# A change to a kernel

A Trainium2 kernel in Tile for eight cores. Each change is traced through the code before it is run; then its result is given, and at the end why.

## The inputs

From the reference program:

~~~python
D_MODEL = 1024
BATCH = 1
SEQ = 1024
DEPTH = 1
D_MIX = D_MODEL
D_PLE = 256
DA = D_MIX // 2
HA = 4
DA_V = DA // HA
DA_QK = DA_V // 2
DB = D_MIX - DA
HB = 16
DB_H = DB // HB
D_IN = 3 * DA + 3 * DB
GRID_W = 64
WIN_R = 8
WIN_C = 16
Q_COLS = 16
K_COLS = 32
ROPE_THETA = 10000.0
EPS = 1e-6
Q_BLOCK = 128
NEG = -1e30
N_GROUPS = 4
EXPERTS_PER_GROUP = 8
N_EXPERTS = N_GROUPS * EXPERTS_PER_GROUP
TOP_K = 2
D_EXPERT = 512
MOE_BLOCK = 128
kernel_name = 'hybrid_diffattn_natten_hmoe_encoder'
_drawn_inputs = setup_float32
def setup_float32(seed: int = 0) -> dict:
    key = jax.random.key(0)
    ks = jax.random.split(key, 25)
    f = jnp.float32
    def nrm(k, shape, scale):
        return jax.random.normal(k, shape, f) * scale
    return {
        'x': nrm(ks[0], (BATCH, SEQ, D_MODEL), 1.0),
        'p': nrm(ks[1], (DEPTH, BATCH, SEQ, D_PLE), 1.0),
        'g_mix': 1.0 + nrm(ks[2], (DEPTH, D_MODEL), 0.02),
        'w_in': nrm(ks[3], (DEPTH, D_MODEL, D_IN), D_MODEL ** -0.5),
        'g_qa': 1.0 + nrm(ks[4], (DEPTH, DA_QK), 0.02),
        'g_ka': 1.0 + nrm(ks[5], (DEPTH, DA_QK), 0.02),
        'lam_q1': nrm(ks[6], (DEPTH, DA_QK), 0.1),
        'lam_k1': nrm(ks[7], (DEPTH, DA_QK), 0.1),
        'lam_q2': nrm(ks[8], (DEPTH, DA_QK), 0.1),
        'lam_k2': nrm(ks[9], (DEPTH, DA_QK), 0.1),
        'g_sub': 1.0 + nrm(ks[10], (DEPTH, DA_V), 0.02),
        'g_qb': 1.0 + nrm(ks[11], (DEPTH, DB_H), 0.02),
        'g_kb': 1.0 + nrm(ks[12], (DEPTH, DB_H), 0.02),
        'rpb': nrm(ks[13], (DEPTH, HB, 2 * WIN_R - 1, 2 * WIN_C - 1), 0.1),
        'w_out': nrm(ks[14], (DEPTH, D_MIX, D_MODEL), D_MIX ** -0.5),
        'g_ffn': 1.0 + nrm(ks[15], (DEPTH, D_MODEL), 0.02),
        'w_rg': nrm(ks[16], (DEPTH, D_MODEL, N_GROUPS), D_MODEL ** -0.5),
        'w_re': nrm(ks[17], (DEPTH, D_MODEL, N_EXPERTS), D_MODEL ** -0.5),
        'w1': nrm(ks[18], (DEPTH, N_EXPERTS, D_MODEL, D_EXPERT), D_MODEL ** -0.5),
        'w3': nrm(ks[19], (DEPTH, N_EXPERTS, D_MODEL, D_EXPERT), D_MODEL ** -0.5),
        'w2': nrm(ks[20], (DEPTH, N_EXPERTS, D_EXPERT, D_MODEL), D_EXPERT ** -0.5),
        'g_plg': 1.0 + nrm(ks[21], (DEPTH, D_MODEL), 0.02),
        'w_plg': nrm(ks[22], (DEPTH, D_MODEL, D_MODEL), D_MODEL ** -0.5),
        'w_ple': nrm(ks[23], (DEPTH, D_PLE, D_MODEL), D_PLE ** -0.5),
        'g_ple': 1.0 + nrm(ks[24], (DEPTH, D_MODEL), 0.02),
    }
def setup_float32(seed=0):
    import zlib
    import numpy as np
    out = dict(_drawn_inputs(seed))
    spreads = {}
    factors = {'g_qa': 2.833,
     'g_ka': 2.73,
     'lam_q1': 2.759,
     'lam_k2': 6.179,
     'g_sub': 3.119,
     'g_qb': 8.0,
     'g_kb': 8.0,
     'rpb': 3.666,
     'g_ffn': 2.73,
     'g_plg': 26.718,
     'g_ple': 25.192}
    for name, (base, spread) in spreads.items():
        noise = np.random.default_rng([zlib.crc32(name.encode()), seed]).standard_normal(out[name].shape)
        drawn = base * np.exp(spread * noise) if base else spread * noise
        out[name] = __import__('jax').numpy.asarray(drawn.astype(out[name].dtype))
    for name, factor in factors.items():
        out[name] = (out[name] * factor).astype(out[name].dtype)
    return out
def setup_inputs():
    return {k: jnp.asarray(v).astype(jnp.bfloat16) for k, v in setup_float32(0).items()}
~~~

## The kernel

This version passes the check below. Parts that the changes do not touch are left out, as marked.

~~~python
import numpy as np
import concourse.bass as bass
import concourse.tile as tile
from concourse import mybir
from concourse.libnrt import PhysicalAddress, get_dma_mask_from_physical, logical_to_physical_core_id
from concourse.kernels.custom_comms import mesh
from concourse.kernels.custom_comms.operand import DstId, remote_transfer
F32, F16, BF16 = mybir.dt.float32, mybir.dt.float16, mybir.dt.bfloat16
U32, I32 = mybir.dt.uint32, mybir.dt.int32
ACT = mybir.ActivationFunctionType
ALU = mybir.AluOpType
AX = mybir.AxisListType
GROUP = [list(range(8))]
EPS = 1e-6
NEG = -1e30
LAM_INIT = 0.2
def input_shard_spec():
    ax = ("core_a", "core_b", "hbm")
    return {
        "w1": (None, ax, None, None),
        "w3": (None, ax, None, None),
        "w2": (None, ax, None, None),
    }
def consts():
    inv = 10000.0 ** (-np.arange(0, 64, 2, dtype=np.float32) / np.float32(64))
    ang = np.arange(1024, dtype=np.float32)[:, None] * inv[None, :].astype(np.float32)
    cos, sin = np.cos(ang), np.sin(ang)
    rope = np.concatenate([cos, cos, -sin, sin], axis=1).astype(np.float32)
    rope = rope.reshape(8, 128, 128).transpose(1, 0, 2).copy()
    e = np.zeros((32, 64, 64), np.float32)
    kc = np.arange(64)[:, None]
    qc = np.arange(64)[None, :]
    cs = np.clip(qc - 8, 0, 48)
    valid = (kc >= cs) & (kc < cs + 16)
    for d in range(31):
        e[d] = ((kc - qc + 15) == d) & valid
    e[31] = np.where(valid, 0.0, NEG)
    import ml_dtypes
    e2 = np.concatenate([e, e], axis=0).reshape(64, 4096).astype(ml_dtypes.bfloat16)
    ident = np.eye(128, dtype=np.float32)
    tri = np.triu(np.ones((128, 128), np.float32))
    return rope, e2, ident, tri
def exchange(tc, tcc, sem, src_of, dst_of, ranks):
    for arm in tc.SwitchCoreId([mybir.EngineType.Pool]):
        me = arm.logical % 8
        base = arm.logical - me
        ps = arm.pa.phys
        to = [(r, logical_to_physical_core_id(base + r, arm.node_id_4, trn_type="TRN2")) for r in ranks]
        to.sort(key=lambda t: bin(get_dma_mask_from_physical(ps, t[1])).count("1"))
        taken, transfers = 0, []
        for r, pd in to:
            free = get_dma_mask_from_physical(ps, pd) & ~taken
            mine = [e for e in range(16) if free >> e & 1]
            mask = sum(1 << e for e in mine[:2 if len(ranks) == 8 else 8])
            taken |= mask
            pa = PhysicalAddress.from_phys(pd)
            transfers.append(remote_transfer(dst_ids=[DstId(rid=pa.rid, pnc=pa.pnc)], dma_engine_mask=mask,
                                             remote_sem=sem.sem, src=src_of(r), dst=dst_of(me)))
        tcc.remote_dma_fused(transfers)
def kernel(tc, ins, outs):
    nc = tc.nc
    rope_np, e2_np, ident_np, tri_np = consts()
    import ml_dtypes
    rope_d = nc.inline_tensor(rope_np, name="c_rope")
    e2_d = nc.inline_tensor(e2_np, name="c_e2")
    id32_d = nc.inline_tensor(ident_np, name="c_id32")
    id16_d = nc.inline_tensor(ident_np.astype(np.float16), name="c_id16")
    idb_d = nc.inline_tensor(ident_np.astype(ml_dtypes.bfloat16), name="c_idb")
    tri_d = nc.inline_tensor(np.concatenate([tri_np, np.ones((128, 128))], 1).astype(np.float16), name="c_tri")
    out = outs[0]
    import contextlib
    with tc.sbuf_pool(name="keep", bufs=1) as keep, contextlib.ExitStack() as stack, \
            tc.psum_pool(name="psA", bufs=3) as psA, tc.psum_pool(name="psB", bufs=2) as psB:
        def bankA(dt=F32):
            return psA.tile([128, 1024 if dt == F32 else 2048], dt, name="A")
        def bankB(dt=F32):
            return psB.tile([128, 512 if dt == F32 else 1024], dt, name="B")
        pid = nc.partition_id()
        midc = tc.sbuf_pool(name="mid", bufs=1, side="right")
        mid = midc.__enter__()
        zt = mid.tile([128, 3, 512], BF16, name="zt")
        sendD = mid.tile([128, 8, 128], F32, name="sendD")
        sendN = mid.tile([128, 8, 64], F32, name="sendN")
        recvD = mid.tile([128, 8, 128], F32, name="recvD")
        recvN = mid.tile([128, 8, 64], F32, name="recvN")
        id16 = keep.tile([128, 128], F16, name="id16")
        idb = keep.tile([128, 128], BF16, name="idb")
        id32 = keep.tile([128, 128], F32, name="id32")
        epsc = keep.tile([128, 1], F32, name="epsc")
        nc.vector.memset(epsc[:], EPS)
        nc.gpsimd.memset(zt[:], 0.0)
        nc.gpsimd.dma_start(out=idb[:], in_=idb_d[:, :])
        nc.gpsimd.dma_start(out=id16[:], in_=id16_d[:, :])
        nc.gpsimd.dma_start(out=id32[:], in_=id32_d[:, :])
        nc.scalar.preload_act_table_set("natural_log_exp_and_others")
        wout = mid.tile([128, 8, 1024], BF16, name="wout")
        W1 = [keep.tile([128, 8, 512], BF16, name=f"W1_{e}") for e in range(4)]
        W3 = []
        pleh = keep.tile([128, 1024], F32, name="pleh")
        xown = mid.tile([128, 1024], BF16, name="xown")
        gffn = keep.tile([128, 1024], BF16, name="gffn")
        gplg = keep.tile([128, 1024], BF16, name="gplg")
        gsub = keep.tile([128, 128], F32, name="gsub")
        wr = keep.tile([128, 8, 36], F32, name="wr")
        gl8 = keep.tile([128, 8], F32, name="gl8")
        iota32 = keep.tile([128, 32], F32, name="iota32")
        iotaX = keep.tile([128, 128, 8], F16, name="iotaX")
        mhalf = keep.tile([128, 1], F32, name="mhalf")
        tokid = keep.tile([128, 8], F32, name="tokid")
        trash = keep.tile([128, 1], F32, name="trash")
        tri = keep.tile([128, 256], F16, name="tri")
        lamt = keep.tile([128, 8], F32, name="lamt")
        xf_all = nc.dram_tensor("xf_all", [1024, 1024], F16)
        acc = [nc.dram_tensor(f"acc{j}", [1152, 512], BF16) for j in range(2)]
        gple = mid.tile([128, 1024], BF16, name="gple")
        pown = mid.tile([128, 256], BF16, name="pown")
        wple = mid.tile([128, 2, 1024], BF16, name="wple")
        gs = mid.tile([128, 128], BF16, name="gs")
        wrb = mid.tile([128, 8, 36], BF16, name="wrb")
        lv = mid.tile([128, 4, 64], BF16, name="lv")
        lpr = mid.tile([128, 2, 64], F32, name="lpr")
        def loads():
            nc.sync.dma_start(out=wrb[:, :, 0:4], in_=ins["w_rg"][0].rearrange("(k p) c -> p k c", p=128))
            nc.sync.dma_start(out=wrb[:, :, 4:36], in_=ins["w_re"][0].rearrange("(k p) c -> p k c", p=128))
            for j, nm in enumerate(["lam_q1", "lam_k1", "lam_q2", "lam_k2"]):
                nc.sync.dma_start(out=lv[:, j, :], in_=ins[nm][0:1, :].partition_broadcast(128))
            nc.sync.dma_start(out=gs[:], in_=ins["g_sub"][0:1, :].partition_broadcast(128))
            nc.sync.dma_start(out=tri[:], in_=tri_d[:, :])
            nc.sync.dma_start(out=xown[:], in_=ins["x"][0, bass.ds(pid * 128, 128), :])
            nc.sync.dma_start(out=pown[:], in_=ins["p"][0, 0, bass.ds(pid * 128, 128), :])
            nc.sync.dma_start(out=wple[:], in_=ins["w_ple"][0].rearrange("(k p) c -> p k c", p=128))
            nc.sync.dma_start(out=gple[:], in_=ins["g_ple"][0:1, :].partition_broadcast(128))
            nc.sync.dma_start(out=gffn[:], in_=ins["g_ffn"][0:1, :].partition_broadcast(128))
            nc.sync.dma_start(out=gplg[:], in_=ins["g_plg"][0:1, :].partition_broadcast(128))
            nc.sync.dma_start(out=wout[:], in_=ins["w_out"][0].rearrange("(k p) c -> p k c", p=128))
            for e in range(4):
                nc.sync.dma_start(out=W1[e][:], in_=ins["w1"][0, e].rearrange("(k p) f -> p k f", p=128))
            for j in range(2):
                for r in range(0, 9, 3):
                    nc.sync.dma_start(out=acc[j][r * 128:r * 128 + 384, :].rearrange("(r p) f -> p r f", p=128), in_=zt[:])
        def embedding():
            nc.gpsimd.tensor_scalar(out=gsub[:], in0=gs[:], scalar1=1.0 - LAM_INIT, scalar2=None, op0=ALU.mult)
            nc.gpsimd.tensor_copy(out=wr[:], in_=wrb[:])
            nc.gpsimd.iota(iota32[:], pattern=[[1, 32]], base=0, channel_multiplier=0, allow_small_or_imprecise_dtypes=True)
            nc.gpsimd.memset(mhalf[:], -0.5)
            nc.gpsimd.iota(iotaX[:], pattern=[[1, 128], [0, 8]], base=0, channel_multiplier=0, allow_small_or_imprecise_dtypes=True)
            nc.gpsimd.iota(tokid[:], pattern=[[128, 8]], base=0, channel_multiplier=1, allow_small_or_imprecise_dtypes=True)
            nc.gpsimd.iota(trash[:], pattern=[[0, 1]], base=1024, channel_multiplier=1, allow_small_or_imprecise_dtypes=True)
            for j in range(2):
                nc.gpsimd.tensor_tensor(out=lpr[:, j, :], in0=lv[:, 2 * j, :], in1=lv[:, 2 * j + 1, :], op=ALU.mult)
            nc.vector.memset(gl8[:], -1.0e30)
            nc.vector.tensor_reduce(out=lamt[:, 0:2], in_=lpr[:], axis=AX.X, op=ALU.add)
            nc.scalar.activation(out=lamt[:, 2:4], in_=lamt[:, 0:2], func=ACT.Exp)
            nc.vector.tensor_tensor(out=lamt[:, 4:5], in0=lamt[:, 3:4], in1=lamt[:, 2:3], op=ALU.subtract)
            nc.vector.tensor_scalar(out=lamt[:, 5:6], in0=lamt[:, 4:5], scalar1=-LAM_INIT, scalar2=None, op0=ALU.add)
            pT = mid.tile([128, 2, 128], BF16, name="pT")
            ps = bankB(BF16)
            for k in range(2):
                nc.tensor.transpose(ps[:, k * 128:k * 128 + 128], pown[:, k * 128:k * 128 + 128], idb[:])
            nc.vector.tensor_copy(out=pT[:].rearrange("p k c -> p (k c)"), in_=ps[:, 0:256])
            pp = bankA()
            for k in range(2):
                for hf in range(2):
                    nc.tensor.matmul(pp[:, hf * 512:hf * 512 + 512], lhsT=pT[:, k, :], rhs=wple[:, k, hf * 512:hf * 512 + 512],
                                     start=k == 0, stop=k == 1)
            nc.scalar.activation(out=pleh[:], in_=pp[:], func=ACT.Square, accum_out=lamt[:, 6:7])
            nc.scalar.activation(out=lamt[:, 6:7], in_=lamt[:, 6:7], func=ACT.Ln, scale=1.0 / 1024, bias=epsc[:])
            nc.scalar.activation(out=lamt[:, 7:8], in_=lamt[:, 6:7], func=ACT.Exp, scale=-0.5)
            nc.vector.tensor_scalar(out=lamt[:, 7:8], in0=lamt[:, 7:8], scalar1=0.5, scalar2=None, op0=ALU.mult)
            nc.vector.scalar_tensor_tensor(out=pleh[:], in0=pp[:], scalar=lamt[:, 7:8], in1=gple[:], op0=ALU.mult, op1=ALU.mult)
        nlam = lamt[:, 5:6]
        with tc.sbuf_pool(name="att", bufs=1, side="right") as att:
            T1 = att.tile([128, 2, 1024], F16, name="T1")
            T2 = att.tile([65, 2, 1024], F16, name="T2")
            TN = att.tile([97, 4, 1024], F16, name="TN")
            VD = att.tile([128, 8, 258], F16, name="VD")
            VN = att.tile([128, 8, 2, 34], F16, name="VN")
            TQ = att.tile([128, 2, 12, 2, 64], BF16, name="TQ")
            ohl = mid.tile([128, 2, 1024], F16, name="ohl")
            oT = mid.tile([128, 2, 8, 128], F16, name="oT")
            oA = mid.tile([128, 4, 128], F32, name="oA")
            osq = mid.tile([128, 4, 128], F32, name="osq")
            mneg = att.tile([128, 3, 8], F16, name="mneg")
            mf = att.tile([128, 2, 8], F32, name="mf")
            lo = [0, 0, 0, 1, 2, 3, 4, 4]
            hi = [3, 3, 4, 5, 6, 7, 7, 7]
            def tq_block(i, kt):
                return (kt - i) + (9 if 2 <= i <= 5 else 3)
            pairs = []
            for kt in range(8):
                il = [i for i in range(8) if lo[i] <= kt <= hi[i]]
                pairs.append((il[0], il[-1]))
            off = [0]
            for a, z in pairs:
                off.append(off[-1] + (z - a + 1) * 128)
            ntr = att.tile([128, 640], BF16, name="ntr")
            def nat_max(h, i):
                S = bankA()
                n = (hi[i] - lo[i] + 1) * 128
                for a in range(0, n, 512):
                    z = min(n, a + 512)
                    nc.tensor.matmul(S[:, a:z], lhsT=TN[0:96, h, i * 128:i * 128 + 128],
                                     rhs=TN[0:96, 2 + h, lo[i] * 128 + a:lo[i] * 128 + z], start=True, stop=True)
                b0 = tq_block(i, lo[i])
                nc.vector.tensor_tensor_reduce(
                    out=ntr[:, 0:n], in0=S[:, 0:n],
                    in1=TQ[:, h, b0:b0 + hi[i] - lo[i] + 1].rearrange("p b a k -> p (b a k)"),
                    scale=1.0, scalar=-3.0e38, op0=ALU.add, op1=ALU.max, accum_out=mf[:, h, i:i + 1])
            def nat_mrow(h, hf):
                hs = slice(hf * 4, hf * 4 + 4)
                nc.vector.tensor_scalar(out=mneg[:, 1 + h, hs], in0=mf[:, h, hs], scalar1=-1.0, scalar2=None, op0=ALU.mult)
                mb = bankB()
                for i in range(4):
                    nc.tensor.matmul(mb[96:97, i * 128:i * 128 + 128], lhsT=mneg[:, 1 + h, hf * 4 + i:hf * 4 + i + 1],
                                     rhs=id16[:], start=True, stop=True, tile_position=(0, 96))
                nc.vector.tensor_copy(out=TN[96:97, h, hf * 512:hf * 512 + 512], in_=mb[96:97, :])
            def nat_score(h, kt):
                a, z = pairs[kt]
                n = (z - a + 1) * 128
                S = bankA()
                for c in range(0, n, 512):
                    e = min(n, c + 512)
                    nc.tensor.matmul(S[:, c:e], lhsT=TN[:, 2 + h, kt * 128:kt * 128 + 128],
                                     rhs=TN[:, h, a * 128 + c:a * 128 + e], start=True, stop=False)
                    for i in range(a + c // 128, a + e // 128):
                        nc.tensor.matmul(S[:, (i - a) * 128:(i - a + 1) * 128],
                                         lhsT=TQ[:, h, tq_block(i, kt)].rearrange("p a k -> p (a k)"),
                                         rhs=idb[:], start=False, stop=i == a + e // 128 - 1)
                nc.scalar.activation(out=PN[:, h, off[kt]:off[kt] + n], in_=S[:, 0:n], func=ACT.Exp)
            def nat_pv(i):
                O = bankB()
                Ov = O[:, 0:68].rearrange("p (h d) -> p h d", h=2)
                for h in range(2):
                    for kt in range(lo[i], hi[i] + 1):
                        c = off[kt] + (i - pairs[kt][0]) * 128
                        nc.tensor.matmul(Ov[:, h, 0:33], lhsT=PN[:, h, c:c + 128], rhs=VN[:, kt, h, 0:33],
                                         start=kt == lo[i], stop=kt == hi[i])
                rc = smw.tile([128, 2], F32, name="rcn")
                nc.vector.reciprocal(out=rc[:], in_=Ov[:, :, 32])
                nc.vector.tensor_tensor(out=sendN[:, i, :].rearrange("p (h d) -> p h d", h=2), in0=Ov[:, :, 0:32],
                                        in1=rc[:].unsqueeze(2).to_broadcast([128, 2, 32]), op=ALU.mult)
            def dif_max(i):
                S = bankA()
                for hf in range(2):
                    nc.tensor.matmul(S[:, hf * 512:hf * 512 + 512], lhsT=T1[:, 0, i * 128:i * 128 + 128],
                                     rhs=T1[:, 1, hf * 512:hf * 512 + 512], start=True, stop=True)
                nc.vector.tensor_reduce(out=mneg[:, 0, i:i + 1], in_=S[:], axis=AX.X, op=ALU.max, negate=True)
            def dif_mrow(hf):
                mb = bankB()
                for i in range(4):
                    nc.tensor.matmul(mb[64:65, i * 128:i * 128 + 128], lhsT=mneg[:, 0, hf * 4 + i:hf * 4 + i + 1],
                                     rhs=id16[:], start=True, stop=True)
                nc.vector.tensor_copy(out=T2[64:65, 0, hf * 512:hf * 512 + 512], in_=mb[64:65, :])
            def dif_score(kt):
                S = bankA()
                for hf in range(2):
                    o = S[:, hf * 512:hf * 512 + 512]
                    nc.tensor.matmul(o, lhsT=T1[:, 1, kt * 128:kt * 128 + 128], rhs=T1[:, 0, hf * 512:hf * 512 + 512],
                                     start=True, stop=False)
                    nc.tensor.matmul(o, lhsT=T2[:, 1, kt * 128:kt * 128 + 128], rhs=T2[:, 0, hf * 512:hf * 512 + 512],
                                     start=False, stop=True)
                nc.scalar.activation(out=PT[:, kt, :], in_=S[:], func=ACT.Exp)
            def dif_pv(i):
                O = bankB()
                for kt in range(8):
                    lt = PT[:, kt, i * 128:i * 128 + 128]
                    nc.tensor.matmul(O[:, 0:129], lhsT=lt, rhs=VD[:, kt, 0:129], start=kt == 0, stop=False)
                    nc.tensor.matmul(O[:, 0:128], lhsT=lt, rhs=VD[:, kt, 130:258], start=False, stop=kt == 7)
                rc = smw.tile([128, 1], F32, name="rc")
                nc.vector.reciprocal(out=rc[:], in_=O[:, 128:129])
                nc.scalar.activation(out=sendD[:, i, :], in_=O[:, 0:128], func=ACT.Copy, scale=rc[:])
            with tc.sbuf_pool(name="pr", bufs=1, side="right") as pr, tc.sbuf_pool(name="prw", bufs=2, side="right") as prw:
                gm = pr.tile([128, 8], BF16, name="gm")
                gm32 = pr.tile([128, 8], F32, name="gm32")
                wraw = pr.tile([128, 8, 448], BF16, name="wraw")
                whi = pr.tile([128, 8, 448], F16, name="whi")
                wlo = pr.tile([128, 8, 384], F16, name="wlo")
                xT = pr.tile([128, 8, 1024], BF16, name="xT")
# ... lines 279 to 284 left out
                for kh in range(2):
                    c0 = 0
                    for n, (o, w) in enumerate(offs):
                        engs[n % 2].dma_start(out=wraw[:, kh * 4:kh * 4 + 4, c0:c0 + w],
                                              in_=w_in[:, kh * 4:kh * 4 + 4, bass.ds(o, w)])
                        c0 += w
                    for t in range(kh, 8 if kh else 1):
                        nc.sync.dma_start_transpose(out=xT[:, :, t * 128:(t + 1) * 128],
                                                    in_=ins["x"][0, t * 128:(t + 1) * 128, :])
                rp = pr.tile([30, 2, 32], BF16, name="rp")
# ... lines 295 to 298 left out
                e2 = pr.tile([64, 64, 64], BF16, name="e2")
                nc.scalar.dma_start(out=e2[:].rearrange("p a b -> p (a b)"), in_=e2_d[:, :])
                gains = pr.tile([128, 2, 64], BF16, name="gains")
                for j, nm in enumerate(["g_qa", "g_ka"]):
                    nc.scalar.dma_start(out=gains[:, j, :], in_=ins[nm][0:1, :].partition_broadcast(128))
                gnb = pr.tile([128, 2, 32], BF16, name="gnb")
                for j, nm in enumerate(["g_qb", "g_kb"]):
                    nc.scalar.dma_start(out=gnb[:, j, :], in_=ins[nm][0:1, :].partition_broadcast(128))
                rope = pr.tile([128, 8, 128], F32, name="rope")
                nc.scalar.dma_start(out=rope[:], in_=rope_d[:, :, :])
                loads()
                gn = pr.tile([128, 4, 32], F32, name="gn")
# ... lines 311 to 313 left out
                g32 = pr.tile([128, 2, 64], F32, name="g32")
                for j, s in enumerate([0.125, 1.0]):
                    nc.gpsimd.tensor_scalar(out=g32[:, j, :], in0=gains[:, j, :], scalar1=s, scalar2=None, op0=ALU.mult)
                Ct = pr.tile([128, 8, 2, 64], F32, name="Ct")
                St = pr.tile([128, 8, 2, 64], F32, name="St")
# ... lines 319 to 325 left out
                cst6 = pr.tile([128, 6], F32, name="cst6")
                nc.vector.memset(cst6[:, 0:2], 1.0 / 64)
                nc.vector.memset(cst6[:, 2:6], 1.0 / 32)
                ones = pr.tile([128, 1], BF16, name="ones")
# ... lines 330 to 334 left out
                rpT = pr.tile([64, 30], BF16, name="rpT")
                ps = bankB(BF16)
                nc.tensor.transpose(ps[0:64, 0:30], rp[:].rearrange("p a b -> p (a b)"), idb[0:30, 0:30])
                nc.vector.tensor_copy(out=rpT[:], in_=ps[0:64, 0:30])
                rpv = rpT[:].rearrange("p (h r) -> p h r", h=2)
                for half in range(2):
# ... lines 341 to 362 left out
                def project(b):
                    pp = bankA()
                    ppv = pp[:].rearrange("p (t c) -> p t c", t=2)
                    xs = pr.tile([128, 8, 256], BF16, name="xs")
# ... lines 367 to 378 left out
                def post(b, ppv):
                    sm = prw.tile([128, 64], F32, name="sm")
# ... lines 381 to 389 left out
                    sq = prw.tile([128, 2, 256], F32, name="sq")
# ... lines 391 to 406 left out
                    nq = prw.tile([128, 2, 2, 64], F32, name="nq")
                    nc.vector.tensor_tensor(out=nq[:], in0=ppv[:, :, 0:128].rearrange("p t (g d) -> p t g d", d=64),
                                            in1=f6[:, :, 0:2].unsqueeze(3).to_broadcast([128, 2, 2, 64]), op=ALU.mult)
                    nn = prw.tile([128, 2, 4, 32], F32, name="nn")
                    nc.vector.tensor_tensor(out=nn[:], in0=ppv[:, :, 128:256].rearrange("p t (g d) -> p t g d", d=32),
                                            in1=f6[:, :, 2:6].unsqueeze(3).to_broadcast([128, 2, 4, 32]), op=ALU.mult)
                    ra = prw.tile([128, 2, 2, 64], F32, name="ra")
                    rb = prw.tile([128, 2, 2, 64], F32, name="rb")
# ... lines 415 to 420 left out
                    st = prw.tile([128, 2, 704], F16, name="st")
# ... lines 422 to 434 left out
                    return st
                def turn(b, st):
                    tp = bankA(F16)
                    tpv = tp[:].rearrange("p (s t c) -> p s t c", s=8, t=2)
                    for t in range(2):
                        for s, (a, w) in enumerate([(0, 128), (128, 128), (0, 64), (256, 64), (320, 96), (416, 96), (512, 96), (608, 96)]):
                            nc.tensor.transpose(tpv[0:w, s, t, :], st[:, t, a:a + w], id16[:])
                    cs = slice(b * 256, b * 256 + 256)
                    tq = tp[:].rearrange("p (s c) -> p s c", s=8)
                    nc.vector.tensor_copy(out=T1[:, :, cs], in_=tq[:, 0:2, :])
                    nc.scalar.copy(out=T2[0:64, :, cs], in_=tq[0:64, 2:4, :])
                    nc.scalar.copy(out=TN[0:96, :, cs], in_=tq[0:96, 4:8, :])
                pps = [project(0), project(1)]
                for b in range(4):
                    st = post(b, pps[b])
                    if b < 2:
                        pps.append(project(b + 2))
                    turn(b, st)
                    for i in [[], [0, 1], [2, 3], [4, 5, 6, 7]][b]:
# ... lines 454 to 456 left out
            for e in range(4):
                W3.append(late1.tile([128, 8, 512], BF16, name=f"W3_{e}"))
                nc.sync.dma_start(out=W3[e][:], in_=ins["w3"][0, e].rearrange("(k p) f -> p k f", p=128))
            W2 = [late1.tile([128, 4, 1024], BF16, name=f"W2_{e}") for e in range(1)]
            for e in range(1):
                nc.sync.dma_start(out=W2[e][:], in_=ins["w2"][0, e].rearrange("(k p) f -> p k f", p=128))
            with tc.sbuf_pool(name="sm", bufs=1, side="right", reuse_waits="tile") as smp, tc.sbuf_pool(name="smw", bufs=2, side="right", reuse_waits="tile") as smw:
                PT = smp.tile([128, 8, 1024], F16, name="PT")
                PN = smp.tile([128, 2, off[-1]], F16, name="PN")
# ... lines 466 to 483 left out
        st1 = own.tile([128, 32], F32, name="st1")
        hp = bankA()
        def o_half(n):
            f = slice(n * 512, n * 512 + 512)
            nh = 8 if n else 4
            src = recvN[:] if n else oA[:]
            hi_, lo_ = [ohl[:, l, f].rearrange("p (h d) -> p h d", h=nh) for l in range(2)]
            nc.scalar.copy(out=hi_, in_=src)
            nc.vector.tensor_tensor(out=lo_, in0=src, in1=hi_, op=ALU.subtract)
            tp = bankB(F16)
            tpv = tp[:].rearrange("p (l k c) -> p l k c", l=2, k=4)
            for l in range(2):
                for k in range(4):
                    nc.tensor.transpose(tpv[:, l, k, :], ohl[:, l, n * 512 + k * 128:n * 512 + k * 128 + 128], id16[:])
                (nc.vector.tensor_copy if l else nc.scalar.copy)(out=oT[:, l, n * 4:n * 4 + 4], in_=tpv[:, l])
            for hf in range(2):
                for l in range(2):
# ... lines 501 to 512 left out
        nc.scalar.activation(out=st1[:, 8:12], in_=st1[:, 4:8], func=ACT.Exp, scale=-0.5)
        nc.gpsimd.tensor_tensor(out=oA[:], in0=oA[:], in1=gsub[:].unsqueeze(1).to_broadcast([128, 4, 128]), op=ALU.mult)
        nc.vector.tensor_tensor(out=oA[:], in0=oA[:], in1=st1[:, 8:12].unsqueeze(2).to_broadcast([128, 4, 128]), op=ALU.mult)
        o_half(0)
        wplg = own.tile([128, 8, 1024], BF16, name="wplg")
        for e in range(1, 4):
            W2.append(own.tile([128, 4, 1024], BF16, name=f"W2_{e}"))
            nc.sync.dma_start(out=W2[e][:], in_=ins["w2"][0, e].rearrange("(k p) f -> p k f", p=128))
        nc.sync.dma_start(out=wplg[:], in_=ins["w_plg"][0].rearrange("(k p) c -> p k c", p=128))
        h = own.tile([128, 1024], F32, name="h")
        for hf in range(2):
            cs = slice(hf * 512, hf * 512 + 512)
            nc.vector.tensor_tensor(out=h[:, cs], in0=hp[:, cs], in1=xown[:, cs], op=ALU.add)
        scr = own.tile([128, 1024], F32, name="scr")
        nc.scalar.activation(out=scr[:], in_=h[:], func=ACT.Square, accum_out=st1[:, 12:13])
        nc.scalar.activation(out=st1[:, 13:14], in_=st1[:, 12:13], func=ACT.Ln, scale=1.0 / 1024, bias=epsc[:])
        nc.scalar.activation(out=st1[:, 14:15], in_=st1[:, 13:14], func=ACT.Exp, scale=-0.5)
        xf = own.tile([128, 1024], F32, name="xf", tag="xf")
        nc.vector.scalar_tensor_tensor(out=xf[:], in0=h[:], scalar=st1[:, 14:15], in1=gffn[:], op0=ALU.mult, op1=ALU.mult)
        xf16 = own.tile([128, 1024], F16, name="xf16", tag="xf16")
        nc.scalar.copy(out=xf16[:], in_=xf[:])
        mesh.tile_mesh_einops_device(tc, xf_all[:, :], xf16[:], repeat="R p f -> S (R p) f", replica_groups=GROUP, stream="x")
        xfT = own.tile([128, 8, 128], F32, name="xfT", tag="xfT")
        tp = bankA()
        for k in range(8):
            nc.tensor.transpose(tp[:, k * 128:k * 128 + 128], xf[:, k * 128:k * 128 + 128], id32[:])
        nc.vector.tensor_copy(out=xfT[:, 0:4], in_=tp[:, 0:512].rearrange("p (k c) -> p k c", k=4))
        nc.scalar.copy(out=xfT[:, 4:8], in_=tp[:, 512:1024].rearrange("p (k c) -> p k c", k=4))
        lp = bankB()
        for k in range(8):
            nc.tensor.matmul(lp[:, 0:36], lhsT=xfT[:, k, :], rhs=wr[:, k, :], start=k == 0, stop=k == 7)
        lg = own.tile([128, 32], F32, name="lg")
        nc.vector.tensor_copy(out=gl8[:, 0:4], in_=lp[:, 0:4])
        g8 = own.tile([128, 8], F32, name="g8")
        gi = own.tile([128, 8], U32, name="gi")
        nc.vector.max(out=g8[:], in_=gl8[:])
        nc.vector.max_index(out=gi[:], in_max=g8[:], in_values=gl8[:])
        gif = own.tile([128, 16], F32, name="gif")
        nc.vector.tensor_copy(out=gif[:, 0:1], in_=gi[:, 0:1])
        nc.vector.tensor_scalar(out=gif[:, 1:2], in0=g8[:, 0:1], scalar1=-1.0, scalar2=None, op0=ALU.mult)
        oh4 = own.tile([128, 4], F32, name="oh4")
        nc.vector.tensor_scalar(out=oh4[:], in0=iota32[:, 0:4], scalar1=gif[:, 0:1], scalar2=-1.0e30, op0=ALU.not_equal, op1=ALU.mult)
        nc.vector.tensor_tensor(out=lg[:].rearrange("p (g e) -> p g e", g=4), in0=lp[:, 4:36].rearrange("p (g e) -> p g e", g=4),
                                in1=oh4[:].unsqueeze(2).to_broadcast([128, 4, 8]), op=ALU.add)
        eg = own.tile([128, 4], F32, name="eg")
        nc.scalar.activation(out=eg[:], in_=gl8[:, 0:4], func=ACT.Exp, bias=gif[:, 1:2], accum_out=gif[:, 2:3])
        e8 = own.tile([128, 8], F32, name="e8")
        ei = own.tile([128, 8], U32, name="ei")
        nc.vector.max(out=e8[:], in_=lg[:])
        nc.vector.max_index(out=ei[:], in_max=e8[:], in_values=lg[:])
        nc.vector.tensor_copy(out=gif[:, 4:6], in_=ei[:, 0:2])
        nc.vector.tensor_tensor(out=gif[:, 6:7], in0=e8[:, 1:2], in1=e8[:, 0:1], op=ALU.subtract)
        nc.scalar.activation(out=gif[:, 7:8], in_=gif[:, 6:7], func=ACT.Exp)
        nc.vector.scalar_tensor_tensor(out=gif[:, 8:9], in0=gif[:, 7:8], scalar=1.0, in1=gif[:, 2:3], op0=ALU.add, op1=ALU.mult)
        nc.vector.reciprocal(out=gif[:, 9:10], in_=gif[:, 8:9])
        nc.vector.tensor_tensor(out=gif[:, 10:11], in0=gif[:, 7:8], in1=gif[:, 9:10], op=ALU.mult)
        G1 = own.tile([128, 32], F32, name="G1")
        G2 = own.tile([128, 32], F32, name="G2")
        nc.vector.tensor_scalar(out=G1[:], in0=iota32[:], scalar1=gif[:, 4:5], scalar2=gif[:, 9:10], op0=ALU.is_equal, op1=ALU.mult)
        nc.vector.tensor_scalar(out=G2[:], in0=iota32[:], scalar1=gif[:, 5:6], scalar2=gif[:, 10:11], op0=ALU.is_equal, op1=ALU.mult)
        nc.vector.tensor_tensor(out=G1[:], in0=G1[:], in1=G2[:], op=ALU.add)
        gp = bankB()
        nc.tensor.transpose(gp[0:32, 0:128], G1[:], id32[:])
        GT = own.tile([32, 128], F32, name="GT")
        nc.vector.tensor_copy(out=GT[:], in_=gp[0:32, 0:128])
        GR = own.tile([4, 8, 128], F32, name="GR")
        mesh.tile_mesh_einops_device(tc, GR[:], GT[:], rearrange="R (S e) t -> S e R t", replica_groups=GROUP, stream="g")
        midc.__exit__(None, None, None)
        Gs = own.tile([128, 8, 4], F32, name="Gs")
        gp = bankB()
        for t in range(8):
            nc.tensor.transpose(gp[:, t * 4:t * 4 + 4], GR[:, t, :], id32[0:4, 0:4])
        M = own.tile([128, 8, 4], F16, name="M")
        nc.vector.tensor_scalar(out=M[:].rearrange("p t e -> p (t e)"), in0=gp[:, 0:32], scalar1=0.0, scalar2=None, op0=ALU.is_gt)
        nc.vector.tensor_copy(out=Gs[:].rearrange("p t e -> p (t e)"), in_=gp[:, 0:32])
        cp = bankB()
        cpv = cp[:, 0:32].rearrange("p (t e) -> p t e", e=4)
        nc.tensor.matmul(cpv, lhsT=tri[:, 0:128], rhs=M[:], start=True, stop=False)
        for t in range(7):
            nc.tensor.matmul(cpv[:, t + 1:8], lhsT=tri[:, 128:256], rhs=M[:, t, :].unsqueeze(1).to_broadcast([128, 7 - t, 4]),
                             start=False, stop=t == 6)
        for t in range(8):
            nc.tensor.matmul(cp[:, 32:36], lhsT=tri[:, 128:256], rhs=M[:, t, :], start=t == 0, stop=t == 7)
        slot = own.tile([128, 8, 4], F32, name="slot")
        slot16 = own.tile([128, 4, 8], F16, name="slot16")
        nc.vector.tensor_tensor(out=slot[:], in0=cpv, in1=M[:], op=ALU.mult)
        nc.vector.tensor_scalar(out=slot16[:].rearrange("p e t -> p t e"), in0=slot[:], scalar1=-1.0, scalar2=None, op0=ALU.add)
        TW = own.tile([128, 8, 4, 4], F16, name="TW")
        nc.gpsimd.memset(TW[:], 1.0)
        nc.gpsimd.tensor_copy(out=TW[:, :, :, 0], in_=tokid[:].unsqueeze(2).to_broadcast([128, 8, 4]))
        nc.gpsimd.tensor_copy(out=TW[:, :, :, 1], in_=Gs[:])
        cmax = own.tile([128, 1], F32, name="cmax")
        cmaxi = own.tile([128, 1], I32, name="cmaxi")
        cp36 = own.tile([128, 4], F32, name="cp36")
        fin = stack.enter_context(tc.sbuf_pool(name="fin", bufs=1, side="right", reuse_waits="tile"))
        recvY = [fin.tile([128, 8, 512], BF16, name=f"recvY{j}") for j in range(2)]
        og = [fin.tile([128, 8, 512], BF16, name=f"og{j}") for j in range(2)]
        last = contextlib.ExitStack()
        tcc = last.enter_context(tc.collective(replica_groups=GROUP, shared_outs=[t[:] for t in recvY + og], sems=4, stream="y"))
        with tc.sbuf_pool(name="ex", bufs=1, side="right") as ex, tc.sbuf_pool(name="exw", bufs=2, side="right") as exw:
            info = ex.tile([128, 4, 4], F32, name="info")
            idg = ex.tile([128, 4], U32, name="idg")
            ids = ex.tile([128, 4], U32, name="ids")
            inv = ex.tile([128, 4], F32, name="inv")
            def dispatch(e):
                OH = exw.tile([128, 128, 8], F16, name="OH")
                nc.vector.tensor_tensor(out=OH[:], in0=iotaX[:], in1=slot16[:, e, :].unsqueeze(1).to_broadcast([128, 128, 8]),
                                        op=ALU.is_equal)
                ip = bankB()
                for t in range(8):
                    nc.tensor.matmul(ip[:, 0:4], lhsT=OH[:, :, t], rhs=TW[:, t, e, :], start=t == 0, stop=t == 7)
                nc.vector.tensor_copy(out=idg[:, e:e + 1], in_=ip[:, 0:1])
                XG = ex.tile([128, 1024], F16, name=f"XG{e}")
                nc.gpsimd.indirect_dma_start(out=XG[:], out_offset=None, in_=xf_all[:, :],
                                             in_offset=bass.IndirectOffsetOnAxis(ap=idg[:, e:e + 1], axis=0))
                nc.vector.tensor_copy(out=info[:, e, :], in_=ip[:, 0:4])
                nc.vector.tensor_scalar(out=inv[:, e:e + 1], in0=info[:, e, 2:3], scalar1=-1.0, scalar2=1.0, op0=ALU.mult, op1=ALU.add)
                nc.vector.scalar_tensor_tensor(out=ids[:, e:e + 1], in0=inv[:, e:e + 1], scalar=trash[:], in1=info[:, e, 0:1],
                                               op0=ALU.mult, op1=ALU.add)
                return XG
            def hidden(e, XG):
                tp = bankA(F16)
                for k in range(8):
                    nc.tensor.transpose(tp[:, k * 128:k * 128 + 128], XG[:, k * 128:k * 128 + 128], id16[:])
                XT = exw.tile([128, 8, 128], F16, name="XT")
                nc.vector.tensor_copy(out=XT[:].rearrange("p k c -> p (k c)"), in_=tp[:, 0:1024])
                hT = exw.tile([128, 512], F16, name="hT")
                hs = exw.tile([128, 512], F32, name="hs")
                h13 = bankA()
                for j, W in enumerate([W1, W3]):
                    for f in range(4):
                        for k in range(8):
                            nc.tensor.matmul(h13[:, j * 512 + f * 128:j * 512 + f * 128 + 128],
                                             lhsT=W[e][:, k, f * 128:f * 128 + 128], rhs=XT[:, k, :], start=k == 0, stop=k == 7)
                    if j == 0:
                        nc.scalar.activation(out=hs[:], in_=h13[:, 0:512], func=ACT.Silu)
                nc.vector.tensor_tensor(out=hT[:], in0=hs[:], in1=h13[:, 512:1024], op=ALU.mult)
                return hT
            def output(e, hT):
                for hf in range(2):
                    yp = bankB()
                    for f in range(4):
                        nc.tensor.matmul(yp[:], lhsT=hT[:, f * 128:f * 128 + 128], rhs=W2[e][:, f, hf * 512:hf * 512 + 512],
                                         start=f == 0, stop=f == 3)
                    ys = exw.tile([128, 512], BF16, name="ys")
                    if hf:
                        nc.vector.tensor_scalar(out=ys[:], in0=yp[:], scalar1=info[:, e, 1:2], scalar2=None, op0=ALU.mult)
                    else:
                        nc.scalar.activation(out=ys[:], in_=yp[:], func=ACT.Copy, scale=info[:, e, 1:2])
                    nc.gpsimd.indirect_dma_start(out=acc[hf][:, :], out_offset=bass.IndirectOffsetOnAxis(ap=ids[:, e:e + 1], axis=0),
                                                 in_=ys[:], in_offset=None, compute_op=ALU.add)
            def expert_round():
                XG = [dispatch(e) for e in range(4)]
                prev = None
                for e in range(4):
                    hT = hidden(e, XG[e])
                    if prev is not None:
                        output(e - 1, prev)
                    prev = hT
                output(3, prev)
            expert_round()
            nc.vector.tensor_copy(out=cp36[:], in_=cp[:, 32:36])
            nc.vector.tensor_reduce(out=cmax[:], in_=cp36[:], axis=AX.X, op=ALU.max)
            nc.vector.tensor_copy(out=cmaxi[:], in_=cmax[:])
            cnt = nc.values_load(cmaxi[0:1, 0:1], min_val=0, max_val=1024)
            with tc.If(cnt > 128):
                with tc.For_i(0, 7, 1):
                    nc.vector.tensor_scalar(out=slot16[:], in0=slot16[:], scalar1=-128.0, scalar2=None, op0=ALU.add)
                    expert_round()
        for hf in range(2):
            exchange(tc, tcc, tcc.sems[hf], lambda r: acc[hf][r * 128:r * 128 + 128, :],
                     lambda me: recvY[hf][:, me, :], range(8))
        hg = own.tile([128, 1024], F16, name="hg", tag="xf16")
        hgT = own.tile([128, 8, 128], F16, name="hgT", tag="xfT")
        zp = bankA()
        for hf in range(2):
            cs = slice(hf * 512, hf * 512 + 512)
            tcc.wait_inc(tcc.sems[hf], 16, acquire=[recvY[hf][:]])
            mp = bankB()
            for r in range(8):
                nc.tensor.matmul(mp[:], lhsT=idb[:], rhs=recvY[hf][:, r, :], start=r == 0, stop=r == 7)
            nc.vector.tensor_tensor(out=h[:, cs], in0=h[:, cs], in1=mp[:], op=ALU.add)
            nc.scalar.activation(out=scr[:, cs], in_=h[:, cs], func=ACT.Square, accum_out=st1[:, 16 + hf:17 + hf])
            nc.vector.tensor_tensor(out=hg[:, cs], in0=h[:, cs], in1=gplg[:, cs], op=ALU.mult)
            tp = bankB(F16)
            for k in range(4):
                nc.tensor.transpose(tp[:, k * 128:k * 128 + 128], hg[:, hf * 512 + k * 128:hf * 512 + k * 128 + 128], id16[:])
            nc.vector.tensor_copy(out=hgT[:, hf * 4:hf * 4 + 4].rearrange("p k c -> p (k c)"), in_=tp[:, 0:512])
            for zf in range(2):
                for k in range(hf * 4, hf * 4 + 4):
                    nc.tensor.matmul(zp[:, zf * 512:zf * 512 + 512], lhsT=hgT[:, k, :], rhs=wplg[:, k, zf * 512:zf * 512 + 512],
                                     start=k == 0, stop=k == 7)
        nc.vector.tensor_tensor(out=st1[:, 18:19], in0=st1[:, 16:17], in1=st1[:, 17:18], op=ALU.add)
        nc.vector.tensor_scalar(out=st1[:, 19:20], in0=st1[:, 18:19], scalar1=1.0 / 1024, scalar2=EPS, op0=ALU.mult, op1=ALU.add)
        nc.gpsimd.tensor_tensor(out=st1[:, 20:21], in0=st1[:, 19:20], in1=mhalf[:], op=ALU.pow)
        nc.vector.tensor_scalar(out=st1[:, 21:22], in0=st1[:, 20:21], scalar1=0.5, scalar2=None, op0=ALU.mult)
        ob = own.tile([128, 1024], BF16, name="ob")
        for hf in range(2):
            cs = slice(hf * 512, hf * 512 + 512)
            nc.scalar.activation(out=scr[:, cs], in_=zp[:, cs], func=ACT.Tanh, scale=st1[:, 21:22])
            nc.vector.scalar_tensor_tensor(out=scr[:, cs], in0=scr[:, cs], scalar=1.0, in1=pleh[:, cs], op0=ALU.add, op1=ALU.mult)
            nc.vector.tensor_tensor(out=ob[:, cs], in0=scr[:, cs], in1=h[:, cs], op=ALU.add)
        for hf in range(2):
            exchange(tc, tcc, tcc.sems[2 + hf], lambda r: ob[:, hf * 512:hf * 512 + 512], lambda me: og[hf][:, me, :], [0])
        with tc.If(pid == 0):
            for hf in range(2):
                tcc.wait_inc(tcc.sems[2 + hf], 64, acquire=[og[hf][:]])
                for r in range(0, 8, 4):
                    (nc.sync if r else nc.scalar).dma_start(
                        out=out[0, r * 128:r * 128 + 512, hf * 512:hf * 512 + 512].rearrange("(r p) f -> p r f", p=128),
                        in_=og[hf][:, r:r + 4, :])
        last.close()
~~~

## The check

Each version is built for the chip and then run in the instruction-level simulator with its race detector on. The run must end, and the outputs must be finite and agree with the reference within bounds. A version can fail by a data race, a semaphore race, a deadlock, NaN or inf, wrong values, a read of memory that it has not written, or a refusal by the build. The simulator fills memory that was never written with NaN and refuses most reads of bytes that still belong to an earlier tile. Tile gives a tile its slot at its first write; tiles of one tag take their slots in the order in which the code first writes them, while other ready work may be reordered; a deadlock over slots is found when the kernel is built. The race detector takes semaphore waits and drains, with what follows from them, as order. Queue order serves between TensorE's matmuls and transposes, except in the row-tile case below; on another engine it does not order a compute instruction's write after an earlier compute instruction's read, whatever the distance. It also counts as data races, when nothing orders them, two engines on one PSUM bank and 32-partition quadrant, reads included; two matmuls from different row tiles of one tiling mode into one bank and quadrant; and two Pool instructions in which different Q7 cores both read or both write the same 16 partitions, the cores being counted from each operand's start partition. A wait on an engine's compute instruction covers its earlier compute instructions. Most reads of SBUF or PSUM bytes last written under another tensor's name are refused, padding included.

## Change 1, to the kernel above

~~~diff
--- before.py
+++ after.py
@@ -2,9 +2,7 @@
 import concourse.bass as bass
 import concourse.tile as tile
 from concourse import mybir
-from concourse.libnrt import PhysicalAddress, get_dma_mask_from_physical, logical_to_physical_core_id
 from concourse.kernels.custom_comms import mesh
-from concourse.kernels.custom_comms.operand import DstId, remote_transfer
 F32, F16, BF16 = mybir.dt.float32, mybir.dt.float16, mybir.dt.bfloat16
 U32, I32 = mybir.dt.uint32, mybir.dt.int32
 ACT = mybir.ActivationFunctionType
@@ -40,23 +38,6 @@
     ident = np.eye(128, dtype=np.float32)
     tri = np.triu(np.ones((128, 128), np.float32))
     return rope, e2, ident, tri
-def exchange(tc, tcc, sem, src_of, dst_of, ranks):
-    for arm in tc.SwitchCoreId([mybir.EngineType.Pool]):
-        me = arm.logical % 8
-        base = arm.logical - me
-        ps = arm.pa.phys
-        to = [(r, logical_to_physical_core_id(base + r, arm.node_id_4, trn_type="TRN2")) for r in ranks]
-        to.sort(key=lambda t: bin(get_dma_mask_from_physical(ps, t[1])).count("1"))
-        taken, transfers = 0, []
-        for r, pd in to:
-            free = get_dma_mask_from_physical(ps, pd) & ~taken
-            mine = [e for e in range(16) if free >> e & 1]
-            mask = sum(1 << e for e in mine[:2 if len(ranks) == 8 else 8])
-            taken |= mask
-            pa = PhysicalAddress.from_phys(pd)
-            transfers.append(remote_transfer(dst_ids=[DstId(rid=pa.rid, pnc=pa.pnc)], dma_engine_mask=mask,
-                                             remote_sem=sem.sem, src=src_of(r), dst=dst_of(me)))
-        tcc.remote_dma_fused(transfers)
 def kernel(tc, ins, outs):
     nc = tc.nc
     rope_np, e2_np, ident_np, tri_np = consts()
@@ -680,8 +661,8 @@
                     nc.vector.tensor_scalar(out=slot16[:], in0=slot16[:], scalar1=-128.0, scalar2=None, op0=ALU.add)
                     expert_round()
         for hf in range(2):
-            exchange(tc, tcc, tcc.sems[hf], lambda r: acc[hf][r * 128:r * 128 + 128, :],
-                     lambda me: recvY[hf][:, me, :], range(8))
+            tcc.remote_dma_broadcast_einops(recvY[hf][:], acc[hf][0:1024, :], remote_sem=tcc.sems[hf],
+                                            rearrange="R (S p) f -> S p R f")
         hg = own.tile([128, 1024], F16, name="hg", tag="xf16")
         hgT = own.tile([128, 8, 128], F16, name="hgT", tag="xfT")
         zp = bankA()
@@ -713,10 +694,11 @@
             nc.vector.scalar_tensor_tensor(out=scr[:, cs], in0=scr[:, cs], scalar=1.0, in1=pleh[:, cs], op0=ALU.add, op1=ALU.mult)
             nc.vector.tensor_tensor(out=ob[:, cs], in0=scr[:, cs], in1=h[:, cs], op=ALU.add)
         for hf in range(2):
-            exchange(tc, tcc, tcc.sems[2 + hf], lambda r: ob[:, hf * 512:hf * 512 + 512], lambda me: og[hf][:, me, :], [0])
+            tcc.remote_dma_broadcast_einops(og[hf][:], ob[:, hf * 512:hf * 512 + 512], remote_sem=tcc.sems[2 + hf],
+                                            repeat="R p f -> S p R f")
         with tc.If(pid == 0):
             for hf in range(2):
-                tcc.wait_inc(tcc.sems[2 + hf], 64, acquire=[og[hf][:]])
+                tcc.wait_inc(tcc.sems[2 + hf], 16, acquire=[og[hf][:]])
                 for r in range(0, 8, 4):
                     (nc.sync if r else nc.scalar).dma_start(
                         out=out[0, r * 128:r * 128 + 512, hf * 512:hf * 512 + 512].rearrange("(r p) f -> p r f", p=128),
~~~

### Trace

1. The hunks, in order.
 - Imports: `PhysicalAddress`, `get_dma_mask_from_physical`, `logical_to_physical_core_id`, `DstId` and `remote_transfer` go.
 - The helper `exchange` goes, with its `SwitchCoreId` arms on Pool, its engine masks and `remote_dma_fused`.
 - After the experts: two `remote_dma_broadcast_einops` calls, from `acc[hf][0:1024, :]` (DRAM, BF16) to `recvY[hf]` (SBUF `[128, 8, 512]`), on `tcc.sems[0..1]`, with a rearrange.
 - At the end: two calls, from `ob[:, hf*512:hf*512+512]` to `og[hf]`, on `tcc.sems[2..3]`, with a repeat, to all cores instead of rank 0.
 - The wait on `sems[2 + hf]` goes from 64 to 16. No pool, tag or PSUM tile changes.

2. Does any name remain in use after its removal? `exchange` had two call sites, and both are replaced. The five imported names occur only inside `exchange`. `mesh` stays and is used for `xf_all` and `GR`. `tcc` comes from `tc.collective(..., sems=4, stream="y")`, and indices 0, 1, 2 and 3 are used. This closes.

3. The first exchange, shapes and indices. The source is rows 0..1023 of `acc[hf]`, read as `(S p) f` with S=8, p=128, f=512. The result `S p R f` gives each receiver S a tile `[128, 8, 512]`, with R the sender.
 - Sender 0 to receiver 0: rows 0..127 into `recvY[hf][:, 0, :]`.
 - Sender 3 to receiver 5: rows 640..767 into `recvY[hf][:, 3, :]`.
 - Sender 7 to receiver 7: rows 896..1023 into `recvY[hf][:, 7, :]`.
 The old lambdas gave `acc[hf][r*128:r*128+128]` to `recvY[hf][:, me, :]`, with r the receiver and me the sender. The maps agree. The trash rows 1024..1151 are excluded by `0:1024`, as before. The later sum over r reads all eight slots.

4. Is the form one that the kernel already exercises? `mesh.tile_mesh_einops_device(tc, GR[:], GT[:], rearrange="R (S e) t -> S e R t", ...)` has the same letters: S indexes the receiver inside the source and R the sender in the destination. It supports the meaning of S and R, although it goes through another call. Here the source is DRAM and the destination SBUF, both BF16, so no cast is involved. Partition p is the leading destination dimension, so no later dimension steps partitions. The DMA hazard on an SBUF view such as `(k p) f -> p k f` does not arise.

5. Are the reads of `acc` ordered after the scatter-adds? The accumulating `indirect_dma_start` writes precede the call in code, on the same DRAM tensors, inside and outside the `tc.If`. The new call takes `acc[hf]` directly as its input access pattern, so Tile sees a read after a write on the tensor. The Trainium skill says same-queue DMAs are not ordered and that the completion semaphore is what counts; Tile generates that wait from the recorded access. The old source was also an `acc` slice passed in `src`. No new unordered read appears.

6. First semaphore count. The old code gave each of 8 transfers `mine[:2]`, two engines at most. A receiver then gets 8 senders × 2 increments = 16, matching the unchanged `wait_inc(tcc.sems[hf], 16, ...)`. In the replacement each sender again serves 8 destinations; 16 SDMA engines over 8 destinations is two each, so 8 × 2 = 16. The printed wait of 16 fits that division. The mask selection itself is now inside the call.

7. Second exchange, shapes. The source is `ob` columns hf*512..+511, `[128, 512]`, as `p f`. The pattern `R p f -> S p R f` repeats it to each S, giving `[128, 8, 512]` with sender R in slot R.
 - hf=0, sender 0: `og[0][:, 0, :]` on every core.
 - hf=0, sender 4: `og[0][:, 4, :]`.
 - hf=1, sender 7: `og[1][:, 7, :]`.
 Core 0 writes slots 0..3 and 4..7 to rows r*128..r*128+511, so output row block R comes from core R. This agrees with the old map.

8. Second semaphore count: is 16 too early? Previously one destination took `mine[:8]`, eight engines, and 8 senders × 8 = 64 on core 0. Now eight destinations share each sender's engines, two each, so core 0 receives 8 × 2 = 16. Waiting for 64 would have hung; 16 is the full count under that division. A partial count would be dangerous, since the skill warns that only the full increment says all data landed. Each sem carries one transfer set, so no second stream fills the count. The suspicion closes by the arithmetic of step 6.

9. Cores 1..7 now receive writes into `og` and 16 increments on `sems[2]` and `sems[3]`, while the wait sits under `tc.If(pid == 0)`. Can these bytes or counts hurt anything?
 - Bytes: `og` is allocated on every core from `fin`, with no later tile over it; `fin` is entered on `stack` and outlives the code. It is listed in `shared_outs=[t[:] for t in recvY + og]`, so its readiness as a remote target is announced on each core. Only core 0 reads it. No local write of `og` exists to race with.
 - Counts: no printed line on cores 1..7 waits on, clears or reuses `sems[2..3]`. A clear inside `last.close()` would have to be ordered with these increments; the printed lines show neither such a clear nor its order. This remains the chief residual risk, a semaphore race.

10. Does the early half of `og` see complete `ob`? `ob[:, cs]` is written by VectorE for both halves before the calls, and each call reads the matching half. Tile tracks the access. `ob` is not written again, so a long-running send meets no later write.

11. Does the removed `SwitchCoreId` take a needed wait with it? It chose constants per core, and its transfer went through `remote_dma_fused`. The receiver waits with `acquire` lists remain at both sites. `acquire=[recvY[hf][:]]` precedes the matmuls, and `acquire=[og[hf][:]]` precedes the output DMAs. Nothing else depended on the arms.

12. Remote writes and transposes: the skill warns of crossbar transposes beside remote writes. The `dma_start_transpose` calls fill `xT` at the start. Attention depends on them, and `h` and then `acc` and `ob` follow from attention on each core. A fast peer's broadcast of `ob` needs `recvY` from all cores, hence every core past its transposes. This closes.

13. Weighing: maps, dtypes, counts and source ordering agree at both sites. The riskiest new access is the eight-way write of `og` with its counts, of which seven cores make no use. For core 0 it is closed by `tcc.wait_inc(tcc.sems[2 + hf], 16, acquire=[og[hf][:]])`, and for the bytes elsewhere by `shared_outs` and the absence of any reader. The forecast is a pass, with a semaphore race at the close as the main alternative.

Verdict before the run: it passes the check (chance of passing: 70 in 100).

### Result

The version failed with a semaphore race.

~~~text
concourse.bass_interp.WorkerRaceCondition: Worker process crashed during simulation: 2 (exit code 1), 3 (exit code 1), 4 (exit code 1), 5 (exit code 1), 6 (exit code 1), 7 (exit code 1), 8 (exit code 1)
Worker 2 raised bass_rust.SemaphoreRace: SP (I-5422) waits for semaphore $107 collective_6_88 >= 16, which counts Pool (I-4799) (incremented it to 18), but core 1 (I-2794), which incremented it to 2, is not ordered after it: on hardware it may land before the wait and be what the wait sees instead.
(The other workers' errors are in this exception's `raised`, and on stderr.)
~~~

## Trying a fix

Worker 2 reports that its SP waits for $107 >= 16 and counts Pool (I-4799), which raised it to 18, while core 1's increment to 2 (I-2794) is not ordered after that Pool increment. The only `wait_inc` under a condition is `tcc.wait_inc(tcc.sems[2 + hf], 16, acquire=[og[hf][:]])`. Off core 0 the arm is not taken, so the join pads the count by 16: 2 + 16 = 18. The changed send to every core also delivers 8 × 2 = 16 real increments there, which the old send to `[0]` did not. The closing wait can be met by padding while a sender's increment is outstanding. Step 9 looked for a clear, not for this padding. A repair that keeps the send to every core can announce 16 on all cores. Hoisting the declaration above the `If` does that and covers both semaphores; `recvY`'s waits are already unconditional.

~~~diff
--- before.py
+++ after.py
@@ -697,7 +697,8 @@
             tcc.remote_dma_broadcast_einops(og[hf][:], ob[:, hf * 512:hf * 512 + 512], remote_sem=tcc.sems[2 + hf],
                                             repeat="R p f -> S p R f")
+        for hf in range(2):
+            tcc.wait_inc(tcc.sems[2 + hf], 16, acquire=[og[hf][:]])
         with tc.If(pid == 0):
             for hf in range(2):
-                tcc.wait_inc(tcc.sems[2 + hf], 16, acquire=[og[hf][:]])
                 for r in range(0, 8, 4):
                     (nc.sync if r else nc.scalar).dma_start(
~~~

Both arms now inherit the same total, so the join has nothing to pad, and the closing wait for 16 on each core counts exactly the eight senders' increments of 2. Core 0's output DMAs still read `og[hf]` after its count, through `acquire`. The declaration executes nothing, and no space or buffer changes. The remaining risk is a second fault hidden by the first, or a dependency carried badly into the arm; both seem small. Chance of passing: 88 in 100.

The patched version passed the check.

The run confirms that hoisting both declarations above the `If` clears the fault. It cures it, gives up nothing of the change, and the passing check was not repeated on a chip. No other printed place needs mending.

## Why change 1 failed

The deciding rules come from the tools' settled facts: where arms announce different totals on one slot, the join pads the others up to the largest, and another core's increment that a `>=` wait did not count must be ordered after the wait or after the increments it counted. Eight unordered senders are neither on a padded core. In the passing kernel `exchange(..., [0])` sent to rank 0 only, so a pad of 64 elsewhere met no remote increment.

Core 0 takes the arm with its true 16, and no printed line reads `og` on the other cores.

The trace in hindsight. Step 9 went wrong. It reached the right semaphores and cores, but claimed "no printed line on cores 1..7 waits on, clears or reuses `sems[2..3]`" and placed the remaining risk in a possible clear in `last.close()`. It assumed that a `wait_inc` under an untaken `tc.If(pid == 0)` leaves nothing behind elsewhere. The join's pad and the wait for every announced count at the kernel's end both follow from that line.

With the padding rule in hand, the printed code gave the test: the diff widens the destinations from `[0]` to every S while the `If` stays. On each of cores 1..7 a semaphore's total is then 32, where the announced count is 16. The patched version leaves 16 against 16.

Step 8 counted correctly for core 0, but checked no other core. On cores 1..7 its claim "so no second stream fills the count" is false, because the pad adds to the same semaphore. Step 13 repeated the error by dismissing the counts "of which seven cores make no use".

To carry over. When a send to one rank becomes a broadcast to all, compare on every core the increments that arrive with the count announced on the path which that core takes. A `wait_inc` left inside a rank-dependent `If` makes the join pad the other cores, and the pad collides with the new remote increments.
